# A change to a kernel

A Trainium2 kernel in raw Bass. Each change is traced through the code before it is run; then its result is given, and at the end why.

## The inputs

From the reference program:

~~~python
D_MODEL = 1024
BATCH = 1
SEQ = 256
DEPTH = 2
DEC_BATCH = 8
DEC_SEQ = 1
PAST_LEN = 2048
PAGE_SIZE = 128
N_META = 16
NH_M = 4
DH_M = 128
W_M = NH_M * DH_M
MLSTM_CHUNK = 128
C_CONV = 512
CONV_W = 31
H_A = 8
KV_A = 2
DH_A = 64
ROT_DIM = DH_A // 4
ROPE_THETA = 500000.0
WINDOW = 128
ATTN_BLOCK = WINDOW
D_FF = 2816
FFN_CONV_W = 3
IN_SIZES = (W_M, W_M, W_M, NH_M, NH_M, W_M, C_CONV, C_CONV, H_A * DH_A, KV_A * DH_A, KV_A * DH_A, 3 * D_MODEL)
IN_COLS = sum(IN_SIZES)
RMS_EPS = 1e-6
LN_EPS = 1e-5
kernel_name = "hybrid_mlstm_conformer_swa_step"
_drawn_inputs = setup_inputs
def setup_inputs(seed: int = 0) -> dict:
    key = jax.random.key(seed)
    ks = list(jax.random.split(key, 40))
    def nrm(shape, scale):
        return scale * jax.random.normal(ks.pop(), shape, jnp.float32)
    wb = min(WINDOW, PAST_LEN)
    d = {}
    d['x_prompt'] = nrm((BATCH, SEQ, D_MODEL), 1.0)
    d['x_sample'] = nrm((DEC_BATCH, DEC_SEQ, D_MODEL), 1.0)
    d['state_mlstm_c'] = nrm((DEPTH, DEC_BATCH, NH_M, DH_M, DH_M), 0.05)
    d['state_mlstm_n'] = nrm((DEPTH, DEC_BATCH, NH_M, DH_M), 0.1)
    d['state_mlstm_m'] = nrm((DEPTH, DEC_BATCH, NH_M), 1.0)
    d['state_conv'] = nrm((DEPTH, DEC_BATCH, CONV_W - 1, C_CONV), 0.5)
    d['cache_swa_k'] = nrm((DEPTH, DEC_BATCH, wb, KV_A, DH_A), 1.0)
    d['cache_swa_v'] = nrm((DEPTH, DEC_BATCH, wb, KV_A, DH_A), 1.0)
    d['state_ffn_conv'] = nrm((DEPTH, DEC_BATCH, FFN_CONV_W - 1, D_FF), 1.0)
    d['meta_tokens'] = nrm((N_META, D_MODEL), 1.0)
    d['norm1_g'] = 1.0 + nrm((DEPTH, D_MODEL), 0.02)
    d['w_in'] = nrm((DEPTH, D_MODEL, IN_COLS), D_MODEL ** -0.5)
    d['b_igate'] = nrm((DEPTH, NH_M), 0.1)
    d['b_fgate'] = 3.0 + nrm((DEPTH, NH_M), 0.5)
    d['w_mlstm_out'] = nrm((DEPTH, W_M, D_MODEL), W_M ** -0.5)
    d['w_dconv'] = nrm((DEPTH, CONV_W, C_CONV), CONV_W ** -0.5)
    d['b_dconv'] = nrm((DEPTH, C_CONV), 0.02)
    d['ln_conv_g'] = 1.0 + nrm((DEPTH, C_CONV), 0.02)
    d['ln_conv_b'] = nrm((DEPTH, C_CONV), 0.02)
    d['w_conv_out'] = nrm((DEPTH, C_CONV, D_MODEL), C_CONV ** -0.5)
    d['attn_sinks'] = nrm((DEPTH, H_A), 0.5)
    d['w_attn_out'] = nrm((DEPTH, H_A * DH_A, D_MODEL), (H_A * DH_A) ** -0.5)
    d['b_merge'] = nrm((DEPTH, 3 * D_MODEL), 0.02)
    d['w_out'] = nrm((DEPTH, D_MODEL, D_MODEL), D_MODEL ** -0.5)
    d['norm2_g'] = 1.0 + nrm((DEPTH, D_MODEL), 0.02)
    d['w_ffn_gate'] = nrm((DEPTH, D_MODEL, D_FF), D_MODEL ** -0.5)
    d['w_ffn_up'] = nrm((DEPTH, D_MODEL, D_FF), D_MODEL ** -0.5)
    d['w_ffn_conv'] = nrm((DEPTH, FFN_CONV_W, D_FF), FFN_CONV_W ** -0.5)
    d['b_ffn_conv'] = nrm((DEPTH, D_FF), 0.02)
    d['w_ffn_down'] = nrm((DEPTH, D_FF, D_MODEL), D_FF ** -0.5)
    d['final_norm_g'] = 1.0 + nrm((D_MODEL,), 0.02)
    return d
def setup_inputs(seed=0):
    import zlib
    import numpy as np
    out = dict(_drawn_inputs(seed))
    spreads = {}
    factors = {'attn_sinks': 5.553, 'b_merge': 3.838, 'final_norm_g': 2.797}
    for name, (base, spread) in spreads.items():
        noise = np.random.default_rng([zlib.crc32(name.encode()), seed]).standard_normal(out[name].shape)
        drawn = base * np.exp(spread * noise) if base else spread * noise
        out[name] = __import__('jax').numpy.asarray(drawn.astype(out[name].dtype))
    for name, factor in factors.items():
        out[name] = (out[name] * factor).astype(out[name].dtype)
    return out
~~~

## The kernel

This version passes the check below. Parts that the changes do not touch are left out, as marked.

~~~python
from contextlib import ExitStack
import numpy as np
import concourse.bass as bass
from concourse import mybir
F32 = mybir.dt.float32
F32R = mybir.dt.float32r
ALU = mybir.AluOpType
ACT = mybir.ActivationFunctionType
AX = mybir.AxisListType
P = 128
D_MODEL = 1024
SEQ = 256
DEPTH = 2
NS = 8
PAST_LEN = 2048
N_META = 16
# ... lines 17 to 24 left out
R_A = H_A // KV_A
DH_A = 64
ROT_DIM = DH_A // 4
# ... lines 28 to 34 left out
T = NP + NS
KD = D_MODEL // P
KC = C_CONV // P
KF = D_FF // P
BLOCKS = [(0, 128), (128, 128), (256, 16)]
# ... lines 40 to 52 left out
_at = 0
for _name, _w in CONST_WIDTHS:
# ... lines 55 to 62 stand in the diff
_at = 0
for _block in VEC_ROWS:
    for _name, _w in _block:
# ... lines 66 to 72 stand in the diff
        a, b = CONST_AT[name]
        return c[:, a:b]
    part("ident")[:] = np.eye(P)
    part("ones")[:] = 1.0
    half = ROT_DIM // 2
# ... lines 78 to 106 left out
    def add(kind, i, nk, ncol, tiles, k0=0):
        out.append((kind, i, nk, ncol, tiles, k0))
    for kind, count in (("glub", 4), ("glua", 4), ("ka", 1), ("va", 1), ("qa", 4)):
# ... lines 110 to 112 left out
    for kind, count in (("km", 4), ("vm", 4), ("qm", 4), ("o", 4), ("g", 24)):
        for i in range(count):
            add(kind, i, KD, P, [(kind, i)])
    for kind in ("yc", "yb", "ya"):
# ... lines 117 to 129 left out
PIECES = weight_pieces()
N_PIECES = len(PIECES)
SLOTS = 6
AHEAD = 4
# ... lines 134 to 136 left out
STEP = {(p[0], p[1]): n for n, p in reversed(list(enumerate(PIECES)))}
RUNS = [(n, kind, t) for n, p in enumerate(PIECES) for kind, t in p[4]]
N_RUNS = len(RUNS)
RUNS_THROUGH = [sum(1 for r in RUNS if r[0] <= n) for n in range(N_PIECES)]
LAST_RUN = {(kind, t): r for r, (n, kind, t) in enumerate(RUNS)}
FIRST_RUN = {(kind, t): r for r, (n, kind, t) in reversed(list(enumerate(RUNS)))}
TILES = sorted(LAST_RUN, key=lambda k: LAST_RUN[k])
TILE_NO = {k: i for i, k in enumerate(TILES)}
# ... lines 145 to 151 left out
for _n in range(N_PIECES):
# ... lines 153 to 156 left out
CONV_FROM, CONV_TO = 8, 51
# ... lines 158 to 166 left out
def dve_share(n):
# ... lines 168 to 179 stand in the diff
Y_BLOCKS = [(N_META, P), (N_META + P, P), (NP, NS)]
def program(nc, ins, outs):
    (x_prompt, x_sample, state_c, state_n, state_m, state_conv, cache_k, cache_v, state_ffn, meta, norm1_g, w_in,
     b_igate, b_fgate, w_mlstm_out, w_dconv, b_dconv, ln_g, ln_b, w_conv_out, attn_sinks, w_attn_out, b_merge,
     w_out, norm2_g, w_ffn_gate, w_ffn_up, w_ffn_conv, b_ffn_conv, w_ffn_down, final_g, consts) = ins
    (y_prompt, y_sample, p_c, p_n, p_m, p_conv, p_k, p_v, p_ffn, s_c, s_n, s_m, s_conv, s_k, s_v, s_ffn) = outs
    with ExitStack() as ctx:
        def sb(name, shape, dt=F32):
            return ctx.enter_context(nc.sbuf_tensor(name, shape, dt))
# ... lines 189 to 191 left out
        w_hi = [sb(f"w_hi{i}", [P, 1024], F32R) for i in range(SLOTS)]
        x = sb("x", [P, KD, T])
        h_hi = sb("h_hi", [P, KD, T], F32R)
# ... lines 195 to 200 stand in the diff
        small = sb("small", [P, 128])
        zone = {}
# ... lines 203 to 205 left out
        def at(name, shape, offset_floats, dt=F32):
            size = int(np.prod(shape[1:]))
            assert offset_floats + size <= arena_floats, (name, offset_floats, size)
            zone[name] = (offset_floats, offset_floats + size)
            return nc.alloc_sbuf_tensor_at(name, shape, dt, offset=arena_at + 4 * offset_floats)
        TK = KC * T
        gates = at("gates", [P, 24, T], 0)
        h_full = at("h_full", [P, KD, T], KD * T)
        rms = at("rms", [P, T], 16 * T)
        rms_inv = at("rms_inv", [P, T], 17 * T)
        x_rows = at("x_rows", [P, 3, D_MODEL], 0)
# ... lines 217 to 219 left out
        sig_b = at("sig_b", [P, KC, T], o)
# ... lines 221 to 249 left out
        zb_end = o
# ... lines 251 to 284 left out
        y_rows = at("y_rows", [P, 3, D_MODEL], 18 * T)
# ... lines 286 to 301 left out
        last_gates = at("last_gates", [P, 10, KF], zone["ml_hi"][0])
        gate_raw = at("gate_raw", [P, 2, T], zone["ml_hi"][0] + 480)
        ffn_rms = at("ffn_rms", [P, T], zone["ml_lo"][0])
# ... lines 305 to 310 stand in the diff
        n_all = small[:, 20:56]
        a_wt = small[:, 56:80].rearrange("p (b c) -> p b c", b=3)
        unit_small = [small[:, 80 + 16 * i:96 + 16 * i] for i in range(2)]
        samp_small = small[0:64, 112:120]
        ps_tile = [ctx.enter_context(nc.psum_tensor(f"ps_tile{i}", [P, 512], F32)) for i in range(3)]
        work = [ctx.enter_context(nc.psum_tensor(f"work{i}", [P, 512], F32)) for i in range(5)]
# ... lines 317 to 319 left out
        def vcol(name, i=0, n=1):
            a = VEC_AT[name][0] + i
            return vec[:, a:a + n]
        counts = {}
        def sem(name, per_layer, before=0):
            s = ctx.enter_context(nc.semaphore(name))
            counts[name] = (per_layer, before)
            return s
        def value(name, l, k):
            per_layer, before = counts[name]
            return l * per_layer + before + k
        const_in = sem("const_in", 0, 16)
        tables_in = sem("tables_in", 0, 16)
# ... lines 333 to 339 stand in the diff
        values_in = sem("values_in", 16)
        tiny_in = sem("tiny_in", 16 * 5)
        c_in = [sem(f"c_in{i}", 32) for i in range(2)]
        shifted = sem("shifted", 64)
# ... lines 344 to 353 stand in the diff
        keys_turned = sem("keys_turned", 2)
# ... lines 355 to 374 left out
        inv_spread = sem("inv_spread", 4)
# ... lines 376 to 386 stand in the diff
        log_step = sem("log_step", 3)
# ... lines 388 to 414 left out
        y_rows_half = sem("y_rows_half", 0, 6)
# ... lines 416 to 421 stand in the diff
        tap_done = sem("tap_done", KC * CONV_W)
# ... lines 423 to 451 left out
        w_split = [sem(f"w_split{i}", SPLIT_THROUGH[N_PIECES - SLOTS + i]) for i in range(SLOTS)]
# ... lines 453 to 459 left out
        ident, ones = con("ident"), con("ones")
# ... lines 461 to 470 left out
        def weight_source(l, n):
# ... lines 472 to 493 left out
            w = {"out": w_out, "gate": w_ffn_gate, "up": w_ffn_up}[kind]
            return [(whole, w[l, :, i * ncol:(i + 1) * ncol].rearrange("(k p) n -> p k n", p=P))]
# ... lines 496 to 530 stand in the diff
                    with nc.allow_non_contiguous_dma(reason="a few words"):
# ... lines 532 to 556 left out
                def store_conv():
# ... lines 558 to 560 left out
                def store_kv():
# ... lines 562 to 566 left out
                def store_m():
# ... lines 568 to 578 left out
                def store_ffn():
                    sp.wait_ge(gate_rows_ready, value("gate_rows_ready", l, 1))
                    sp.dma_start(p_ffn[l, 0].rearrange("w (c p) -> (w c) p", p=P), gate_rows[0:2 * KF, 0, :]).then_inc(stored, 16)
                    for b in range(NS):
                        half, r = divmod((b + 2) * KF, 5 * KF)
                        sp.dma_start(s_ffn[l, b, 1, :].rearrange("(c p) -> c p", p=P),
                                     gate_rows[r:r + KF, half, :]).then_inc(stored, 16)
                def stores_done():
                    sp.compute_val(value("kv_stored", l, 64))
                    sp.compute_val(value("stored", l, 16 * STORES))
                    sp.compute_val(value("runs_done", l, RUNS_THROUGH[N_PIECES - 2 - SLOTS]))
                    sp.wait_ge(conv_stored, value("conv_stored", l, 32))
                    sp.wait_ge(c_stored[0], value("c_stored0", l, 32))
# ... lines 592 to 598 stand in the diff
                         90: [shift_windows], 132: [store_ffn], N_PIECES - 2: [stores_done]}
                for n in range(N_PIECES):
                    for move in other.get(n, ()):
                        move()
                    used = RUNS_THROUGH[n - SLOTS] if n >= SLOTS else RUNS_THROUGH[n - SLOTS + N_PIECES] - N_RUNS
                    sp.wait_ge(runs_done, value("runs_done", l, used))
# ... lines 605 to 618 stand in the diff
                    pe.wait_ge(took_dve, c - 3)
                turn(work[c % 4][:, 0:P], x_rows[:, 0, c * P:(c + 1) * P], ident)
                turn(work[c % 4][:, P:2 * P], x_rows[:, 1, c * P:(c + 1) * P], ident)
                turn(work[c % 4][:, 2 * P:T], x_rows[0:T - 2 * P, 2, c * P:(c + 1) * P], ident[0:T - 2 * P, 0:T - 2 * P])\
                    .then_inc(x_turned, 1)
            def sum_squares(i, ready):
                pe.wait_ge(squared, ready)
                mm(work[0][:, 0:T], ones[:, 0:P], squares[:, 1 - i, :], start=(i == 0), stop=(i == 1), skip_group_check=True)\
                    .then_inc(squares_summed, 1)
            pe.wait_ge(took_dve, 5)
            for c in range(KD):
                pe.wait_ge(x_squared, c + 1)
                m = mm(work[0][:, 0:T], ones[:, 0:P], x_squares[:, c, :], start=(c == 0), stop=(c == KD - 1))
# ... lines 632 to 644 stand in the diff
                        m = turn(work[1][:, c0:c0 + n], vec_raw[0:n, i, :], ident[0:n, 0:n])
                        c0 += n
                    m.then_inc(vec_turned, 1)
                    for i, n in enumerate((P, P, NS * 2 * KF - 2 * P)):
                        m = turn(work[2][:, i * P:i * P + n], ffn_raw[0:n, i, :], ident[0:n, 0:n])
                    m.then_inc(vec_turned, 1)
# ... lines 651 to 653 left out
                def project(pieces):
                    runs = []
                    for n in pieces:
# ... lines 657 to 659 left out
                        lo = w_lo[n % SLOTS][:, 0:nk * ncol].rearrange("p (k n) -> p k n", k=nk)
                        for j, tile in enumerate(tiles):
# ... lines 662 to 671 left out
                            cols = slice(0, 8) if kind == "if" else slice(j * P, (j + 1) * P)
# ... lines 673 to 677 left out
                    for k in range(KD if runs else 0):
                        if pieces[0] == STEP["gate", 0] and k == 4:
                            sum_norm(0)
                        for n, out, hi, lo in runs:
                            products(n, out, hi, lo, [k], True, True, n == pieces[0])
                def products(n, out, hi, lo, ks, opens, closes, first_use):
# ... lines 684 to 692 stand in the diff
                            if n == STEP["yb", 0]:
# ... lines 694 to 715 left out
                def turn_new_conv():
                    pe.wait_ge(took_dve, value("took_dve", l, DVE_NO["glua", KC - 1] + 1))
                    pe.wait_ge(hist_ready, value("hist_ready", l, 1))
                    for c in range(KC):
                        turn(work[0][0:HIST, c * P:(c + 1) * P], u_pad[:, c, NP:NP + HIST], ident)
                        m = turn(work[3][0:NS, c * P:(c + 1) * P], u_new[:, c, :], ident)
# ... lines 722 to 728 stand in the diff
                        m.then_inc(keys_turned, 1)
                def rotate():
# ... lines 731 to 733 left out
                    for i, bank in enumerate((0, 3, 4, 1, 2)):
                        if bank == 1:
                            pe.wait_ge(keys_ready, value("keys_ready", l, 2))
                        src = qa_t[:, i, :] if i < R_A else ka_t[:, :]
# ... lines 738 to 818 left out
                def turn_ml(i):
                    t0, n = BLOCKS[i]
# ... lines 821 to 854 left out
                def outer(i):
                    h, half = divmod(i, 2)
# ... lines 857 to 924 left out
                def turn_gates():
                    pe.wait_ge(last_gate_kept, value("last_gate_kept", l, KF))
                    for half in range(2):
# ... lines 928 to 934 stand in the diff
                    if n in GROUPS:
# ... lines 936 to 990 left out
                    if n == 58:
# ... lines 992 to 1006 stand in the diff
            return w_raw[n % SLOTS][:, s], w_hi[n % SLOTS][:, s], w_lo[n % SLOTS][:, s]
        def tile_ready(eng, l, tile):
            eng.wait_ge(runs_done, value("runs_done", l, LAST_RUN[tile] + 1))
        @block.scalar
        def _(act):
            go = nc.scalar.activation
            def root_mean(w_sum, n, eps, src, dst, signal):
                act.wait_ge(*w_sum)
                go(dst, src, ACT.Sqrt, bias=eps, scale=1.0 / n).then_inc(signal, 1)
            def load_table(function, column):
                go(small[:, column:column + 1], ones[:, 0:1], function)
            act.wait_ge(const_in, 16)
            load_table(ACT.Sqrt, 118)
# ... lines 1020 to 1025 stand in the diff
                    act.wait_ge(raw_in[n % SLOTS], value(f"raw_in{n % SLOTS}", l, RAW_THROUGH[n]))
                    r, h, _ = split_views(n, 0, PIECES[n][2])
# ... lines 1028 to 1039 stand in the diff
                def take(tile):
                    kind, t = tile
                    src = ps_tile[TILE_NO[tile] % 3]
                    if kind == "gate":
                        act.wait_ge(took_dve, value("took_dve", l, DVE_NO[tile] + 1))
                        if t >= 4:
                            act.wait_ge(act_lo_ready, value("act_lo_ready", l, t - 3))
                        go(last_gates[:, :, t], gate_raw[:, t % 2, T - 10:T], ACT.Copy).then_inc(last_gate_kept, 1)
                        go(gate_buf[:, t % 4, :], gate_raw[:, t % 2, :], ACT.Identity, bias=vcol("b_ffn", t),
                           scale=vcol("w_ffn", 2 * KF + t)).then_inc(gate_first, 1)
# ... lines 1050 to 1057 stand in the diff
                        o = go(o_sig[:, t, :], src, ACT.Copy)
                    elif kind == "g":
# ... lines 1060 to 1066 left out
                    o.then_inc(took_act, 1)
                def open_gates(view, last):
# ... lines 1069 to 1077 stand in the diff
                        act.wait_ge(conv_turned, value("conv_turned", l, half + 1))
                        go(u_hist[:, 4 * half:4 * half + 4, :, :].rearrange("p b t c -> p (b t c)"), work[3 + half][:, 0:480],
                           ACT.Copy).then_inc(hist_ready, 1)
                def take_conv_rows():
                    act.wait_ge(conv_turned, value("conv_turned", l, 3))
                    go(conv_rows[:, :], work[0][0:HIST, :], ACT.Copy)
                    go(conv_rows_s[:, :], work[3][0:NS, :], ACT.Copy).then_inc(hist_ready, 1)
# ... lines 1085 to 1193 left out
                def silus(n):
                    for _, t in PIECES[n][4]:
                        act.wait_ge(gate_conv, value("gate_conv", l, 4 * t + 4))
                        go(gate_buf[:, t % 4, :], gate_buf[:, t % 4, :], ACT.Silu).then_inc(gate_silu, 1)
                def act_his(n):
                    for _, t in PIECES[n][4]:
                        act.wait_ge(took_dve, value("took_dve", l, DVE_NO["up", t] + 1))
                        go(act_hi[:, t, :], gate_buf[:, t % 4, :], ACT.Copy).then_inc(act_hi_ready, 1)
                def take_gate_rows():
# ... lines 1203 to 1210 stand in the diff
                    if n == STEP["out", 1]:
                        load_table(ACT.Sqrt, 19)
# ... lines 1213 to 1218 stand in the diff
                    if n + AHEAD < N_PIECES:
# ... lines 1220 to 1225 stand in the diff
                    if n == 6:
# ... lines 1227 to 1281 left out
                    if n == STEP["down", 1]:
# ... lines 1283 to 1291 stand in the diff
            tt = nc.gpsimd.tensor_tensor
            for i in range(6):
                pool.memset(small[:, 120 + i:121 + i], 0.0).then_inc(runs_done, 1)
            for i in range(2):
                pool.memset(small[:, 126 + i:127 + i], 0.0).then_inc(vec_turned, 1)
            with nc.gpsimd.Fori(0, DEPTH) as l:
                def split_lo(n):
                    nk, ncol = PIECES[n][2], PIECES[n][3]
                    if dve_share(n) < nk:
                        pool.wait_ge(w_hi_ready, value("w_hi_ready", l, n + 1))
                        r, h, lo = split_views(n, dve_share(n), nk)
                        tt(lo, r, h.bitcast(F32), ALU.subtract).then_inc(w_split[n % SLOTS], 1)
# ... lines 1304 to 1361 left out
                        gate_nums()
# ... lines 1363 to 1372 stand in the diff
                if c == 0:
# ... lines 1374 to 1382 left out
                dve.reciprocal(inverse[:, :], root[:, :]).then_inc(rms_inv_ready, 1)
# ... lines 1384 to 1402 stand in the diff
                def second_norm_lo(c):
# ... lines 1404 to 1407 left out
                    tt(xg_lo[:, c, :], h_full[:, c, :], xg_hi[:, c, :].bitcast(F32), ALU.subtract).then_inc(h_lo_ready, 1)
                def take(tile):
# ... lines 1410 to 1413 left out
                    src = bank[:, 0:T]
# ... lines 1415 to 1426 left out
                    elif kind in ("yb", "ya"):
# ... lines 1428 to 1430 left out
                        else:
                            dve.wait_ge(took_dve, value("took_dve", l, DVE_NO["yc", KD - 1] + 1))
                        o = tt(prod[:, t % 2, :], src, gates[:, (KD if kind == "yb" else 0) + t, :], ALU.mult)
                    elif kind in ("out", "down"):
                        tt(x[:, t, :], x[:, t, :], src, ALU.add).then_inc(took_dve, 1)
                        dve.wait_ge(took_dve, value("took_dve", l, DVE_NO[tile] + 1))
                        if kind == "out":
# ... lines 1438 to 1443 stand in the diff
                        buf = gate_buf[:, t % 4, :]
# ... lines 1445 to 1448 left out
                        tt(raw_gate, src, ffn_rms_inv[:, :], ALU.mult).then_inc(took_dve, 1)
                        dve.wait_ge(gate_first, value("gate_first", l, t + 1))
                        stt(buf[:, NP:T], hist[:, :, 0, t], vcol("w_ffn", t), buf[:, NP:T], ALU.mult, ALU.add).then_inc(gate_conv, 1)
                        stt(buf[:, 1:NP], raw_gate[:, 0:NP - 1], vcol("w_ffn", KF + t), buf[:, 1:NP], ALU.mult, ALU.add).then_inc(gate_conv, 1)
# ... lines 1453 to 1461 left out
                    if kind in ("yb", "ya"):
                        dve.wait_ge(took_dve, value("took_dve", l, DVE_NO[tile] + 1))
                        tt(merged[:, t, :], merged[:, t, :], prod[:, t % 2, :], ALU.add).then_inc(merged_ready, 1)
                def taps(first, count):
                    for i in range(first, min(first + count, KC * CONV_W)):
                        tap, c = divmod(i, KC)
                        w, dst, src = vcol("w_dconv", i), uc[:, c, 0:NP], u_pad[:, c, tap:tap + NP]
                        if tap == 0:
# ... lines 1470 to 1476 stand in the diff
                            stt(dst, src, w, dst, ALU.mult, ALU.add).then_inc(tap_done, 1)
                def conv_sample():
# ... lines 1479 to 1481 left out
                    tt(flat, flat, vcol("w_dconv", 0, 120).unsqueeze(1).to_broadcast([P, NS, 120]), ALU.mult).then_inc(hist_sum, 1)
# ... lines 1483 to 1636 left out
                def add_outer(i):
                    h, half = divmod(i, 2)
# ... lines 1639 to 1662 left out
                def divide_nums():
# ... lines 1664 to 1667 left out
                    for h in range(NH_M):
                        dve.wait_ge(ml_hi_ready, value("ml_hi_ready", l, h + 1))
                        tt(ml_lo[:, h, :], num_all[:, h, :], ml_hi[:, h, :].bitcast(F32), ALU.subtract).then_inc(ml_lo_ready, 1)
                def merged_los(n):
                    for kind, t in PIECES[n][4]:
                        dve.wait_ge(merged_hi_ready, value("merged_hi_ready", l, t + 1))
                        tt(h_lo[:, t, :], merged[:, t, :], h_hi[:, t, :].bitcast(F32), ALU.subtract).then_inc(merged_lo_ready, 1)
                def act_los(n):
# ... lines 1676 to 1683 stand in the diff
                for n in range(N_PIECES):
                    kind = PIECES[n][0]
                    if n == STEP["gate", 0]:
# ... lines 1687 to 1692 stand in the diff
                    if n == 17:
# ... lines 1694 to 1742 left out
                    taps(sum(TAPS_AT[:n]), TAPS_AT[n])
# ... lines 1744 to 1750 stand in the diff
          "w_out", "norm2_g", "w_ffn_gate", "w_ffn_up", "w_ffn_conv", "b_ffn_conv", "w_ffn_down", "final_norm_g"]
# ... lines 1752 to 1755 left out
def kernel(**inputs):
# ... lines 1757 to 1763 left out
    for name, a in arrays.items():
        ins.append(nc.dram_tensor(name, a.shape, F32, kind="ExternalInput").ap())
    for i, shape in enumerate(OUTPUTS):
        outs.append(nc.dram_tensor(f"out_{i}", shape, F32, kind="ExternalOutput").ap())
# ... lines 1768 to 1770 left out
~~~

## The check

Each version is built for the chip and then run in the instruction-level simulator with its race detector on. The run must end, and the outputs must be finite and agree with the reference within bounds. A version can fail by a data race, a semaphore race, a deadlock, NaN or inf, wrong values, a read of memory that it has not written, or a refusal by the build. The simulator fills memory that was never written with NaN and refuses most reads of bytes that still belong to an earlier tile.

## Change 1, to the kernel above

~~~diff
--- before.py
+++ after.py
@@ -55,8 +55,8 @@
     CONST_AT[_name] = (_at, _at + _w)
     _at += _w
 CONST_COLS = _at
-VEC_ROWS = [[("norm1", 8), ("norm2", 8), ("b_merge", 24), ("b_dconv", 4), ("ln_g", 4), ("ln_b", 4),
-             ("state_n", 32), ("final", 8)],
+VEC_ROWS = [[("norm2", 8), ("b_merge", 24), ("b_dconv", 4), ("ln_g", 4), ("ln_b", 4),
+             ("state_n", 32)],
             [("b_ffn", 22), ("w_ffn", 66)],
             [("w_dconv", 124)]]
 VEC_AT = {}
@@ -66,7 +66,8 @@
         VEC_AT[_name] = (_at, _at + _w)
         _at += _w
 VEC_COLS = _at
-VEC_DMAS = sum(len(b) for b in VEC_ROWS) - 1
+VEC_DMAS = sum(len(b) for b in VEC_ROWS)
+GAINS = KD * (DEPTH + 1)
 def constants():
     c = np.zeros((P, CONST_COLS), np.float32)
     def part(name):
@@ -168,12 +169,14 @@
     nk, ncol = PIECES[n][2:4]
     if ncol == 8:
         return nk
-    busy = CONV_FROM + AHEAD <= n < CONV_TO or STEP["out", 0] + AHEAD <= n < STEP["gate", 0] + AHEAD
+    if n < 2:
+        return 0
+    busy = CONV_FROM + AHEAD <= n < STEP["gate", 0] + AHEAD
     return nk - (nk * (6 if busy else 4)) // 8
 SPLIT_THROUGH = []
 for _n, _p in enumerate(PIECES):
     _old = SPLIT_THROUGH[_n - SLOTS] if _n >= SLOTS else 0
-    SPLIT_THROUGH.append(_old + 1 + (dve_share(_n) < _p[2]))
+    SPLIT_THROUGH.append(_old + (dve_share(_n) > 0) + (dve_share(_n) < _p[2]))
 MASKS_THROUGH = [1, 2, 4, 6, 8, 10]
 PT_THROUGH = [1, 2, 4, 6, 8, 10]
 STORES = 2 + 1 + 2 + 1 + NS
@@ -195,6 +198,7 @@
         h_lo = sb("h_lo", [P, KD, T], F32R)
         const = sb("const", [P, CONST_COLS])
         vec_raw = sb("vec_raw", [P, 3, P])
+        gains = sb("gains", [P, GAINS])
         vec = sb("vec", [P, VEC_COLS])
         ffn_raw = sb("ffn_raw", [P, 3, P])
         ffn_hist = sb("ffn_hist", [P, NS * 2 * KF])
@@ -305,6 +309,8 @@
         ffn_rms_inv = at("ffn_rms_inv", [P, T], zone["ml_lo"][0] + T)
         xg_hi = at("xg_hi", [P, KD, T], zone["km_t"][0], F32R)
         xg_lo = at("xg_lo", [P, KD, T], zone["c_head0"][0], F32R)
+        xg = at("xg", [P, KD, T], zone["xg_lo"][1])
+        assert zone["xg"][1] <= zb_end
         gate_rows = at("gate_rows", [110, 2, P], zone["ml_hi"][0] + 224)
         sink_b, sink_s, bias_if = small[:, 0:8], small[0:64, 8:9], small[0:8, 9:10]
         m_old, cm_last = small[0:4, 10:18], small[0:4, 18:19]
@@ -333,7 +339,7 @@
         x_in = sem("x_in", 0, 16 * 5)
         raw_in = [sem(f"raw_in{i}", RAW_THROUGH[N_PIECES - SLOTS + i]) for i in range(SLOTS)]
         vec_in = sem("vec_in", 16 * VEC_DMAS)
-        norm_in = sem("norm_in", 16)
+        gains_in = sem("gains_in", 0, 32)
         ffn_in = sem("ffn_in", 32)
         conv_in = sem("conv_in", 16)
         keys_in = sem("keys_in", 16)
@@ -344,10 +350,11 @@
         conv_stored = sem("conv_stored", 32)
         kv_stored = sem("kv_stored", 64)
         stored = sem("stored", 16 * STORES)
-        y_stored = sem("y_stored", 0, 32)
+        y_stored = sem("y_stored", 0, 64)
         c_stored = [sem(f"c_stored{i}", 32) for i in range(2)]
         runs_done = sem("runs_done", N_RUNS, 6)
-        vec_turned = sem("vec_turned", 3, 2)
+        gains_turned = sem("gains_turned", 0, 1)
+        vec_turned = sem("vec_turned", 2, 2)
         x_turned = sem("x_turned", 0, KD)
         squares_summed = sem("squares_summed", 4, 2)
         conv_turned = sem("conv_turned", 3)
@@ -376,11 +383,12 @@
         gates_turned = sem("gates_turned", 1)
         y_turned = sem("y_turned", 0, 6)
         took_act = sem("took_act", len(ACT_NO))
+        xg_hi_ready = sem("xg_hi_ready", KD, KD)
         x_squared = sem("x_squared", 0, KD)
         w_hi_ready = sem("w_hi_ready", N_PIECES)
         rms_ready = sem("rms_ready", 2)
         h_hi_ready = sem("h_hi_ready", 2 * KD)
-        vec_ready = sem("vec_ready", 3)
+        vec_ready = sem("vec_ready", 2)
         hist_ready = sem("hist_ready", 3)
         keys_ready = sem("keys_ready", 2)
         kv_ready = sem("kv_ready", 2)
@@ -416,6 +424,10 @@
         took_dve = sem("took_dve", len(DVE_NO), KD)
         squared = sem("squared", 2 * SQ_STEPS)
         rms_inv_ready = sem("rms_inv_ready", 2)
+        xg_ready = sem("xg_ready", KD, KD)
+        xg_lo_ready = sem("xg_lo_ready", KD, KD)
+        gains_ready = sem("gains_ready", 0, 1)
+        glub_scaled = sem("glub_scaled", 3)
         h_ready = sem("h_ready", 2 * KD)
         h_lo_ready = sem("h_lo_ready", 2 * KD)
         pad_zero = sem("pad_zero", 1)
@@ -496,35 +508,34 @@
         @block.sync
         def _(sp):
             sp.dma_start(const[:, 0:2 * P], consts[:, 0:2 * P]).then_inc(const_in, 16)
+            sp.dma_start(vec_raw[0:KD * DEPTH, 0, :], norm1_g.rearrange("l (r p) -> (l r) p", p=P)).then_inc(gains_in, 16)
+            sp.dma_start(vec_raw[KD * DEPTH:GAINS, 0, :], final_g.rearrange("(r p) -> r p", p=P)).then_inc(gains_in, 16)
             sp.dma_start(x_rows[0:N_META, 0, :], meta).then_inc(x_in, 16)
             sp.dma_start(x_rows[N_META:P, 0, :], x_prompt[0, 0:P - N_META, :]).then_inc(x_in, 16)
             sp.dma_start(x_rows[:, 1, :], x_prompt[0, P - N_META:2 * P - N_META, :]).then_inc(x_in, 16)
             sp.dma_start(x_rows[0:N_META, 2, :], x_prompt[0, SEQ - N_META:SEQ, :]).then_inc(x_in, 16)
             sp.dma_start(x_rows[N_META:N_META + NS, 2, :], x_sample[:, 0, :]).then_inc(x_in, 16)
             with nc.sync.Fori(0, DEPTH) as l:
-                def load_norm():
+                def load_vectors():
                     sp.wait_ge(vec_turned, value("vec_turned", l, 0))
-                    sp.dma_start(vec_raw[0:KD, 0, :], norm1_g[l].rearrange("(r p) -> r p", p=P)).then_inc(norm_in, 16)
-                def load_vectors():
                     sources = {
                         "norm2": norm2_g[l].rearrange("(r p) -> r p", p=P),
                         "b_merge": b_merge[l].rearrange("(r p) -> r p", p=P), "b_dconv": b_dconv[l].rearrange("(r p) -> r p", p=P),
                         "ln_g": ln_g[l].rearrange("(r p) -> r p", p=P), "ln_b": ln_b[l].rearrange("(r p) -> r p", p=P),
-                        "state_n": state_n[l].rearrange("b h p -> (b h) p"), "final": final_g.rearrange("(r p) -> r p", p=P),
+                        "state_n": state_n[l].rearrange("b h p -> (b h) p"),
                         "b_ffn": b_ffn_conv[l].rearrange("(r p) -> r p", p=P),
                         "w_ffn": w_ffn_conv[l].rearrange("t (r p) -> (t r) p", p=P),
                         "w_dconv": w_dconv[l].rearrange("t (r p) -> (t r) p", p=P)}
                     for i, rows in enumerate(VEC_ROWS):
                         r0 = 0
                         for name, n in rows:
-                            if name != "norm1":
-                                sp.dma_start(vec_raw[r0:r0 + n, i, :], sources[name]).then_inc(vec_in, 16)
+                            sp.dma_start(vec_raw[r0:r0 + n, i, :], sources[name]).then_inc(vec_in, 16)
                             r0 += n
                     hist = state_ffn[l].rearrange("b w (c p) -> (b w c) p", p=P)
                     sp.dma_start(ffn_raw[:, 0:2, :], hist[0:2 * P].rearrange("(i p) c -> p i c", p=P)).then_inc(ffn_in, 16)
                     sp.dma_start(ffn_raw[0:NS * 2 * KF - 2 * P, 2, :], hist[2 * P:NS * 2 * KF]).then_inc(ffn_in, 16)
                 def load_states():
-                    sp.wait_ge(runs_done, value("runs_done", l, 0))
+                    sp.wait_ge(runs_done, value("runs_done", l, RUNS_THROUGH[2]))
                     sp.dma_start(conv_raw[:, :, :], state_conv[l].rearrange("b t (c p) -> (t c) b p", p=P)).then_inc(conv_in, 16)
                     sp.dma_start(cache_k_rows[:, :, :], cache_k[l].rearrange("b t g d -> t b (g d)")).then_inc(keys_in, 16)
                     sp.dma_start(cache_v_rows[:, :, :], cache_v[l].rearrange("b t g d -> t b (g d)")).then_inc(values_in, 16)
@@ -592,7 +603,7 @@
                     sp.wait_ge(c_stored[1], value("c_stored1", l, 32))
                     sp.wait_ge(kv_stored, value("kv_stored", l, 64))
                     sp.wait_ge(stored, value("stored", l, 16 * STORES))
-                other = {0: [load_norm], 3: [load_vectors], 6: [load_states], 14: [store_conv], 24: [store_kv], 28: [store_m],
+                other = {3: [load_vectors], 8: [load_states], 14: [store_conv], 24: [store_kv], 28: [store_m],
                          43: [lambda: load_c(0), lambda: load_c(1)],
                          50: [lambda: store_c(0)], 52: [lambda: load_c(2), lambda: store_c(1)], 54: [lambda: load_c(3)],
                          57: [lambda: store_c(2)], 59: [lambda: store_c(3)], 60: [store_c_prompt], 64: [store_n],
@@ -605,14 +616,19 @@
                     for dst, src in weight_source(l, n):
                         sp.dma_start(dst, src).then_inc(raw_in[n % SLOTS], 16)
             sp.wait_ge(shifted, value("shifted", DEPTH, 0))
-            sp.wait_ge(y_rows_half, 6)
-            sp.dma_start(y_prompt[0].rearrange("(i p) d -> p i d", p=P), y_rows[:, 0:2, :]).then_inc(y_stored, 16)
-            sp.dma_start(y_sample[:, 0, :], y_rows[0:NS, 2, :]).then_inc(y_stored, 16)
-            sp.wait_ge(y_stored, 32)
+            for half in range(2):
+                cols = slice(half * 512, (half + 1) * 512)
+                sp.wait_ge(y_rows_half, 3 * half + 2)
+                sp.dma_start(y_prompt[0, :, cols].rearrange("(i p) d -> p i d", p=P), y_rows[:, 0:2, cols]).then_inc(y_stored, 16)
+                sp.wait_ge(y_rows_half, 3 * half + 3)
+                sp.dma_start(y_sample[:, 0, cols], y_rows[0:NS, 2, cols]).then_inc(y_stored, 16)
+            sp.wait_ge(y_stored, 64)
         @block.tensor
         def _(pe):
             mm, turn = nc.tensor.matmul, nc.tensor.transpose
             pe.wait_ge(const_in, 16)
+            pe.wait_ge(gains_in, 32)
+            turn(ps_tile[2][:, 0:GAINS], vec_raw[0:GAINS, 0, :], ident[0:GAINS, 0:GAINS]).then_inc(gains_turned, 1)
             pe.wait_ge(x_in, 16 * 5)
             for c in range(KD):
                 if c >= 4:
@@ -632,13 +648,9 @@
                 if c >= KD - 2:
                     m.then_inc(squares_summed, 1)
             with nc.tensor.Fori(0, DEPTH) as l:
-                def turn_norm():
-                    pe.wait_ge(norm_in, value("norm_in", l, 16))
-                    mm(work[1][:, 0:KD], vec_raw[0:KD, 0, :], ident[0:KD, 0:KD], start=True, stop=True).then_inc(vec_turned, 1)
                 def turn_vectors():
                     pe.wait_ge(vec_in, value("vec_in", l, 16 * VEC_DMAS))
                     pe.wait_ge(ffn_in, value("ffn_in", l, 32))
-                    pe.wait_ge(vec_ready, value("vec_ready", l, 1))
                     c0 = 0
                     for i, rows in enumerate(VEC_ROWS):
                         n = sum(w for _, w in rows)
@@ -684,9 +696,13 @@
                     kind, i, nk, ncol, tiles, k0 = PIECES[n]
                     a_hi, a_lo = {"yb": (conv_hi, conv_lo), "yc": (att_hi, att_lo), "ya": (ml_hi, ml_lo),
                                   "down": (act_hi, act_lo), "gate": (xg_hi, xg_lo), "up": (xg_hi, xg_lo)}.get(kind, (h_hi, h_lo))
+                    if n < 3:
+                        a_hi, a_lo = xg_hi, xg_lo
                     for k in ks:
                         if first_use:
                             if n == 0:
+                                pe.wait_ge(xg_lo_ready, value("xg_lo_ready", l, k + 1 - KD))
+                            if n == 3:
                                 pe.wait_ge(h_lo_ready, value("h_lo_ready", l, k + 1))
                             if n == STEP["gate", 0]:
                                 pe.wait_ge(h_lo_ready, value("h_lo_ready", l, KD + k + 1))
@@ -722,7 +738,7 @@
                     m.then_inc(conv_turned, 1)
                 def turn_keys():
                     pe.wait_ge(keys_in, value("keys_in", l, 16))
-                    pe.wait_ge(vec_ready, value("vec_ready", l, 3))
+                    pe.wait_ge(vec_ready, value("vec_ready", l, 2))
                     for half in range(2):
                         for b in range(4):
                             m = turn(work[1 + half][:, b * P:(b + 1) * P], cache_k_rows[:, 4 * half + b, :], ident)
@@ -928,7 +944,6 @@
                         m = turn(work[1][0:110, half * P:(half + 1) * P],
                                  last_gates[:, 5 * half:5 * half + 5, :].rearrange("p t c -> p (t c)"), ident)
                     m.then_inc(gates_turned, 1)
-                turn_norm()
                 for n in range(N_PIECES):
                     if n in SCORES_AT[1:]:
                         pe.wait_ge(masked, value("masked", l, MASKS_THROUGH[SCORES_AT.index(n) - 1]))
@@ -992,15 +1007,16 @@
                         spread_inverse()
                     if n == STEP["down", 1]:
                         turn_gates()
-            for i, (t0, n) in enumerate(Y_BLOCKS):
-                for half in range(2):
-                    j = 2 * i + half
-                    if j >= 4:
-                        pe.wait_ge(y_rows_half, j - 3)
-                    for c in range(4):
+            for j in range(6):
+                half, i = divmod(j, 3)
+                t0, n = Y_BLOCKS[i]
+                if j >= 4:
+                    pe.wait_ge(y_rows_half, j - 3)
+                for c in range(4):
+                    if i == 0:
                         pe.wait_ge(h_ready, value("h_ready", DEPTH, 4 * half + c + 1))
-                        m = turn(work[1 + j % 4][0:n, c * P:(c + 1) * P], h_full[:, 4 * half + c, t0:t0 + n], ident)
-                    m.then_inc(y_turned, 1)
+                    m = turn(work[1 + j % 4][0:n, c * P:(c + 1) * P], h_full[:, 4 * half + c, t0:t0 + n], ident)
+                m.then_inc(y_turned, 1)
         def split_views(n, k0, k1):
             ncol = PIECES[n][3]
             s = slice(k0 * ncol, k1 * ncol)
@@ -1020,6 +1036,8 @@
             for c in range(KD):
                 act.wait_ge(took_dve, c + 1)
                 go(x_squares[:, c, :], x[:, c, :], ACT.Square).then_inc(x_squared, 1)
+                act.wait_ge(xg_ready, c + 1)
+                go(xg_hi[:, c, :], xg[:, c, :], ACT.Copy).then_inc(xg_hi_ready, 1)
             act.dma_start(const[:, 2 * P:CONST_COLS], consts[:, 2 * P:CONST_COLS]).then_inc(tables_in, 16)
             with nc.scalar.Fori(0, DEPTH) as l:
                 def split_hi(n):
@@ -1028,12 +1046,12 @@
                     go(h, r, ACT.Copy).then_inc(w_hi_ready, 1)
                 def first_norm():
                     root_mean((squares_summed, value("squares_summed", l, 0)), D_MODEL, RMS_EPS, work[0][:, 0:T], rms[:, :], rms_ready)
-                    act.wait_ge(vec_turned, value("vec_turned", l, 1))
-                    go(vec[:, 0:KD], work[1][:, 0:KD], ACT.Copy).then_inc(vec_ready, 1)
-                    split_hi(2)
                     for c in range(KD):
                         act.wait_ge(h_ready, value("h_ready", l, c + 1))
                         go(h_hi[:, c, :], h_full[:, c, :], ACT.Copy).then_inc(h_hi_ready, 1)
+                def next_norm_hi(c):
+                    act.wait_ge(xg_ready, value("xg_ready", l, c + 1))
+                    go(xg_hi[:, c, :], xg[:, c, :], ACT.Copy).then_inc(xg_hi_ready, 1)
                 def second_norm_hi(c):
                     act.wait_ge(h_ready, value("h_ready", l, KD + c + 1))
                     go(xg_hi[:, c, :], h_full[:, c, :], ACT.Copy).then_inc(h_hi_ready, 1)
@@ -1050,8 +1068,12 @@
                         return
                     if tile not in ACT_NO:
                         return
-                    tile_ready(act, l, tile)
                     src = src[:, 0:T]
+                    if kind == "glub" and t < 3:
+                        src = sig_b[:, t, :]
+                        act.wait_ge(glub_scaled, value("glub_scaled", l, t + 1))
+                    else:
+                        tile_ready(act, l, tile)
                     if kind == "glub":
                         o = go(sig_b[:, t, :], src, ACT.Sigmoid)
                     elif kind == "o":
@@ -1069,9 +1091,9 @@
                     act.wait_ge(took_act, value("took_act", l, ACT_NO[last] + 1))
                     go(view, view, ACT.Sigmoid).then_inc(gates_open, 1)
                 def take_vectors():
+                    act.wait_ge(vec_turned, value("vec_turned", l, 1))
+                    go(vec[:, :], work[1][:, 0:VEC_COLS], ACT.Copy).then_inc(vec_ready, 1)
                     act.wait_ge(vec_turned, value("vec_turned", l, 2))
-                    go(vec[:, KD:VEC_COLS], work[1][:, KD:VEC_COLS], ACT.Copy).then_inc(vec_ready, 1)
-                    act.wait_ge(vec_turned, value("vec_turned", l, 3))
                     go(ffn_hist[:, :], work[2][:, 0:NS * 2 * KF], ACT.Copy).then_inc(vec_ready, 1)
                 def take_history():
                     for half in range(2):
@@ -1203,8 +1225,8 @@
                     act.wait_ge(gates_turned, value("gates_turned", l, 1))
                     go(gate_rows[:, :, :].rearrange("p i c -> p (i c)"), work[1][0:110, 0:2 * P], ACT.Copy).then_inc(gate_rows_ready, 1)
                 load_table(ACT.Sqrt, 119)
-                split_hi(0)
-                split_hi(1)
+                for n in range(3):
+                    split_hi(n)
                 first_norm()
                 split_hi(3)
                 for n in range(N_PIECES):
@@ -1213,6 +1235,7 @@
                     if n == STEP["gate", 0]:
                         root_mean((squares_summed, value("squares_summed", l, 2)), D_MODEL, RMS_EPS, work[0][:, 0:T], ffn_rms[:, :],
                                   rms_ready)
+                        load_table(ACT.Silu, 119)
                     for tile in PIECES[n][4]:
                         if LAST_RUN[tile] < RUNS_THROUGH[n]:
                             take(tile)
@@ -1220,6 +1243,8 @@
                         split_hi(n + AHEAD)
                     if PIECES[n][0] == "out":
                         second_norm_hi(PIECES[n][1])
+                    if PIECES[n][0] == "down" and LAST_RUN[PIECES[n][4][0]] < RUNS_THROUGH[n]:
+                        next_norm_hi(PIECES[n][1])
                     kind = PIECES[n][0]
                     if n == 4:
                         take_vectors()
@@ -1283,9 +1308,10 @@
                         take_gate_rows()
             root_mean((squares_summed, value("squares_summed", DEPTH, 0)), D_MODEL, RMS_EPS, work[0][:, 0:T], rms[:, :], rms_ready)
             for j in range(6):
-                n = Y_BLOCKS[j // 2][1]
+                half, i = divmod(j, 3)
+                n = Y_BLOCKS[i][1]
                 act.wait_ge(y_turned, j + 1)
-                o = go(y_rows[0:n, j // 2, (j % 2) * 512:(j % 2 + 1) * 512], work[1 + j % 4][0:n, :], ACT.Copy)
+                o = go(y_rows[0:n, i, half * 512:(half + 1) * 512], work[1 + j % 4][0:n, :], ACT.Copy)
                 o.then_inc(y_rows_half, 1)
         @block.gpsimd
         def _(pool):
@@ -1363,10 +1389,20 @@
         @block.vector
         def _(dve):
             tt, ts, stt = nc.vector.tensor_tensor, nc.vector.tensor_scalar, nc.vector.scalar_tensor_tensor
-            dve.wait_ge(const_in, 16)
+            def next_norm_lo(c, hi_ready):
+                dve.wait_ge(xg_hi_ready, hi_ready)
+                tt(xg_lo[:, c, :], xg[:, c, :], xg_hi[:, c, :].bitcast(F32), ALU.subtract).then_inc(xg_lo_ready, 1)
+            dve.wait_ge(gains_turned, 1)
+            dve.tensor_copy(gains[:, :], ps_tile[2][:, 0:GAINS]).then_inc(gains_ready, 1)
+            dve.wait_ge(gains_ready, 1)
             for c in range(KD):
                 dve.wait_ge(x_turned, c + 1)
                 dve.tensor_copy(x[:, c, :], work[c % 4][:, 0:T]).then_inc(took_dve, 1)
+                dve.wait_ge(took_dve, c + 1)
+                ts(xg[:, c, :], x[:, c, :], gains[:, c:c + 1], None, ALU.mult).then_inc(xg_ready, 1)
+                if c >= 1:
+                    next_norm_lo(c - 1, c)
+            next_norm_lo(KD - 1, KD)
             def square(c, l, k):
                 done = SQ_STEPS * (k - 1)
                 dst = squares[:, 1 if c == 0 else 0, :]
@@ -1384,19 +1420,18 @@
             with nc.vector.Fori(0, DEPTH) as l:
                 def split_lo(n):
                     nk, ncol = PIECES[n][2], PIECES[n][3]
-                    dve.wait_ge(w_hi_ready, value("w_hi_ready", l, n + 1))
-                    r, h, lo = split_views(n, 0, dve_share(n))
-                    tt(lo, r, h.bitcast(F32), ALU.subtract).then_inc(w_split[n % SLOTS], 1)
+                    if dve_share(n) > 0:
+                        dve.wait_ge(w_hi_ready, value("w_hi_ready", l, n + 1))
+                        r, h, lo = split_views(n, 0, dve_share(n))
+                        tt(lo, r, h.bitcast(F32), ALU.subtract).then_inc(w_split[n % SLOTS], 1)
                 def first_norm():
                     inverse_root(value("rms_ready", l, 1), rms, rms_inv)
-                    split_lo(2)
                     dve.wait_ge(rms_inv_ready, value("rms_inv_ready", l, 1))
-                    dve.wait_ge(vec_ready, value("vec_ready", l, 1))
                     def lo(c):
                         dve.wait_ge(h_hi_ready, value("h_hi_ready", l, c + 1))
                         tt(h_lo[:, c, :], h_full[:, c, :], h_hi[:, c, :].bitcast(F32), ALU.subtract).then_inc(h_lo_ready, 1)
                     for c in range(KD):
-                        stt(h_full[:, c, :], x[:, c, :], vcol("norm1", c), rms_inv[:, :], ALU.mult, ALU.mult).then_inc(h_ready, 1)
+                        tt(h_full[:, c, :], xg[:, c, :], rms_inv[:, :], ALU.mult).then_inc(h_ready, 1)
                         if c >= 1:
                             lo(c - 1)
                     lo(KD - 1)
@@ -1438,6 +1473,13 @@
                             ts(h_full[:, t, :], x[:, t, :], vcol("norm2", t), None, ALU.mult).then_inc(h_ready, 1)
                             if t >= 1:
                                 second_norm_lo(t - 1)
+                        else:
+                            gain = gains[:, bass.ds(l * KD + (KD + t), 1)]
+                            ts(xg[:, t, :], x[:, t, :], gain, None, ALU.mult).then_inc(xg_ready, 1)
+                            if t >= 1:
+                                next_norm_lo(t - 1, value("xg_hi_ready", l, t))
+                            if t == KD - 1:
+                                next_norm_lo(t, value("xg_hi_ready", l, t + 1))
                         square(t, l, 1 if kind == "out" else 2)
                         return
                     elif kind == "gate":
@@ -1470,7 +1512,7 @@
                             if c == 0:
                                 dve.wait_ge(took_dve, value("took_dve", l, DVE_NO["glua", KC - 1] + 1))
                                 dve.wait_ge(pad_zero, value("pad_zero", l, 1))
-                                dve.wait_ge(vec_ready, value("vec_ready", l, 2))
+                                dve.wait_ge(vec_ready, value("vec_ready", l, 1))
                             ts(dst, src, w, vcol("b_dconv", c), ALU.mult, ALU.add).then_inc(tap_done, 1)
                         else:
                             dve.wait_ge(tap_done, value("tap_done", l, i - KC + 1))
@@ -1676,8 +1718,7 @@
                     for _, t in PIECES[n][4]:
                         dve.wait_ge(act_hi_ready, value("act_hi_ready", l, t + 1))
                         tt(act_lo[:, t, :], gate_buf[:, t % 4, :], act_hi[:, t, :].bitcast(F32), ALU.subtract).then_inc(act_lo_ready, 1)
-                split_lo(0)
-                split_lo(1)
+                split_lo(2)
                 first_norm()
                 split_lo(3)
                 nc.vector.memset(u_pad[:, :, 0:HIST], 0.0).then_inc(pad_zero, 1)
@@ -1687,6 +1728,9 @@
                         second_norm_lo(KD - 1)
                         inverse_root(value("rms_ready", l, 2), ffn_rms, ffn_rms_inv)
                         dve.wait_ge(rms_inv_ready, value("rms_inv_ready", l, 2))
+                    if n < 3:
+                        tile_ready(dve, l, ("glub", n))
+                        tt(sig_b[:, n, :], ps_tile[n % 3][:, 0:T], rms_inv[:, :], ALU.mult).then_inc(glub_scaled, 1)
                     for tile in PIECES[n][4]:
                         if LAST_RUN[tile] < RUNS_THROUGH[n]:
                             take(tile)
@@ -1744,7 +1788,7 @@
             inverse_root(value("rms_ready", DEPTH, 1), rms, rms_inv)
             dve.wait_ge(rms_inv_ready, value("rms_inv_ready", DEPTH, 1))
             for c in range(KD):
-                stt(h_full[:, c, :], x[:, c, :], vcol("final", c), rms_inv[:, :], ALU.mult, ALU.mult).then_inc(h_ready, 1)
+                tt(h_full[:, c, :], xg[:, c, :], rms_inv[:, :], ALU.mult).then_inc(h_ready, 1)
 INPUTS = ["x_prompt", "x_sample", "state_mlstm_c", "state_mlstm_n", "state_mlstm_m", "state_conv", "cache_swa_k",
           "cache_swa_v", "state_ffn_conv", "meta_tokens", "norm1_g", "w_in", "b_igate", "b_fgate", "w_mlstm_out",
           "w_dconv", "b_dconv", "ln_conv_g", "ln_conv_b", "w_conv_out", "attn_sinks", "w_attn_out", "b_merge",
~~~

### Trace

1. Hunks in order.
- VEC_ROWS loses norm1 and final; VEC_DMAS and GAINS change.
- dve_share gives 0 for n < 2; SPLIT_THROUGH follows it.
- New SBUF `gains` [128, 24]; new arena buffer `xg` after `xg_lo`.
- Semaphores: norm_in goes; gains_in, gains_turned, xg_ready, xg_hi_ready, xg_lo_ready, gains_ready and glub_scaled come; vec_turned and vec_ready drop to 2 a layer; y_stored becomes 64.
- SP: two gain DMAs into `vec_raw`, load_norm removed, load_states moved to 8, output stored in halves.
- PE: gains turned into ps_tile[2], turn_norm removed, pieces 0 to 2 read xg_hi/xg_lo, final turns reordered.
- ACT: xg_hi copies, glub tiles 0 to 2 taken from sig_b, a Silu table load, output order.
- DVE: gains copy, xg products and residues, glub scaling, h_full from xg.

2. Counts. Row block 0 now holds 8+24+4+4+4+32 = 76 rows, the others 88 and 124, all within 128. VEC_DMAS = 6+2+1 = 9, and load_vectors issues one DMA a name, 9 in all. vec_turned gets two increments a layer from turn_vectors, matching `sem("vec_turned", 2, 2)`. take_vectors waits for 1 and 2 and raises vec_ready twice, and the later waits ask for 1 or 2. These agree.

3. Weight splitting. For n = 0 and 1 the DVE skips and the pool takes all of nk, one increment. For an ordinary piece both engines increment, two. The new formula counts exactly those terms. DVE calls split_lo(2) and split_lo(3) before its loop; ACT calls split_hi for 0, 1, 2, then 3. No missing increment appears.

4. The xg chain in the prologue. DVE waits took_dve c+1, writes xg[c] and raises xg_ready; ACT waits xg_ready c+1 and writes xg_hi[c]; DVE then waits xg_hi_ready and writes xg_lo[c]. PE at n = 0 waits `value("xg_lo_ready", l, k + 1 - KD)` = 8l + 8 + k + 1 - 8, so 1 for l = 0, k = 0 and 16 for l = 1, k = 7. Layer 0's down tiles raise the counts from 8 to 16. The last xg_lo is issued at t = 7. No cycle arises.

5. The gains column. In layer l the index is 8l + 8 + t, at most 8 + 8 + 7 = 23, inside 24 columns. Rows 0 to 15 of the turned block hold norm1 for both layers and rows 16 to 23 hold final, so layer 1's down uses final. The read as a scalar follows `dve.wait_ge(gains_ready, 1)`; the Trainium skill's vector page measured stale scalar reads between two consecutive DVE ops with no semaphore. That part is sound.

6. ps_tile[2] holds the turned gains first. Its next writer is the glub run of piece 2, on PE after the n = 0 wait on xg_lo_ready. DVE raises that only after its own wait on gains_ready, so the copy has finished. Bank reuse is ordered.

7. glub tiles 0 to 2. DVE waits tile_ready, writes sig_b[n] = ps_tile[n] * rms_inv and raises glub_scaled; ACT waits glub_scaled n+1, applies Sigmoid in place and raises took_act. PE's bank reuse through took_act therefore follows the DVE read. The rms_inv read follows the rms_inv_ready wait in first_norm. Scaling the product column by column equals scaling the activations.

8. vec_raw: who orders its second write in layer 0? The first writers are `sp.dma_start(vec_raw[0:KD * DEPTH, 0, :], ...)` and the final_g DMA into rows 16 to 23. The reader is `turn(ps_tile[2][:, 0:GAINS], vec_raw[0:GAINS, 0, :], ...)` on PE after const_in 16 and gains_in 32. The second writer is load_vectors at n = 3: norm2 into rows 0 to 7 and b_merge into rows 8 to 31 of block 0, the same bytes.

9. The guard is `sp.wait_ge(vec_turned, value("vec_turned", l, 0))`. For l = 0 that is 0*2 + 2 + 0 = 2. The pool's two starting memsets, `.then_inc(vec_turned, 1)` for i in 0 and 1, supply exactly 2 with no wait before them. The gains turn raises gains_turned instead, for which only DVE waits. So the guard passes without any knowledge of the turn.

10. Could another SP wait before n = 3 supply the order? Before the loop SP only issues DMAs. At n = 0, 1, 2 it waits runs_done for value(0, used), with used = RUNS_THROUGH[n - 6 + N_PIECES] - N_RUNS, at most 0, so the target is at most 6. The pool's six starting memsets meet that. SP never waits on gains_in, and weight loads into fresh slots wait for nothing else. Nothing transitively covers the turn.

11. Therefore in layer 0 the norm2 and b_merge DMAs are unordered with the PE read, and with the gain DMAs' own writes. The DMA page of the Trainium skill says that two DMAs on one queue are not ordered and only the completion semaphore orders them. In layer 1 the target is 4, which layer 0's turn_vectors supplies; the hole is in layer 0 only.

12. Remaining places. Final turns: j = 4 reuses work[1] after y_rows_half 1, j = 5 reuses work[2] after 2, as the ACT order fills them. SP waits 2, 3, 5, 6, each after the ACT copies it stores. y_stored reaches 4 * 16 = 64. The overlap of xg with load_states' buffers rests on omitted offsets; those lines are left out.

13. Weighing. The arithmetic, counts and xg chain hold. The one broken edge is the reuse of vec_raw: a PE read and earlier DMA writes against load_vectors' writes, with a guard already met by the pool's memsets. It is present on every schedule as a missing order, and is met in the first layer's opening. Had timing gone badly, the gains would also be wrong, but the race detector should report first. The forecast is a data race on vec_raw.

Verdict before the run: it fails with a data race (chance of passing: 8 in 100).

### Result

The version failed with a data race.

~~~text
RaceCondition: Single-core race (core 0)
WRITE(vec_raw) without proper synchronization with prior op READ(vec_raw) which is PE instruction #1, but this WRITE is only synchronized with PE instructions through #0. The current op is SDMA packets on HWDGE queue of SP (qSPDynamicHW) engines 0,1,2,3,4,5,6,7 (#11 on engine 0).
Prior Instruction I-1460 :  PE Matmult wait:S[gains_in]>=32 out=[dt.float32@ps_tile2_set:[[512, 128], [1, 24]]] in=[dt.float32@const_set:[[2480, 24], [1, 24]], dt.float32@vec_raw_set:[[384, 24], [1, 128]]] start_tensor_calc=True stop_tensor_calc=True is_transpose=True tile_size=(32, 128) tile_position=(0, 0)  update:S[gains_turned]++1
Current Instruction I-187 :  SP DMACopy out=[dt.float32@vec_raw_set:[[384, 8], [1, 128]], R64[SP_bcreg0_lo:SP_bcreg0_hi]] in=[dt.float32@in_norm2_g_set:R[SP_tmp_185][[128, 8], [1, 128]], R64[SP_bcreg0_lo:SP_bcreg0_hi]] queue=qSPDynamicHW mode=Copy oob_is_err=True cce_op=AluOpType.bypass single_packet=False ant_dge_precooked=True  update:S[vec_in]+=16
~~~

## Trying a fix

Steps 8 to 11 found this fault. The READ is PE instruction #1, the gains turn I-1460, which raises `gains_turned`. The WRITE is I-187, the `norm2` load, ordered only through PE #0. SP must wait for `gains_turned`. Likely the same slip: `load_states` may overwrite `xg`, and `RUNS_THROUGH[2]` omits `first_norm`'s reads.

~~~diff
--- before.py
+++ after.py
@@ -518,4 +518,5 @@
             with nc.sync.Fori(0, DEPTH) as l:
                 def load_vectors():
+                    sp.wait_ge(gains_turned, 1)
                     sp.wait_ge(vec_turned, value("vec_turned", l, 0))
                     sources = {
@@ -536,5 +537,5 @@
                     sp.dma_start(ffn_raw[0:NS * 2 * KF - 2 * P, 2, :], hist[2 * P:NS * 2 * KF]).then_inc(ffn_in, 16)
                 def load_states():
-                    sp.wait_ge(runs_done, value("runs_done", l, RUNS_THROUGH[2]))
+                    sp.wait_ge(runs_done, value("runs_done", l, RUNS_THROUGH[3]))
                     sp.dma_start(conv_raw[:, :, :], state_conv[l].rearrange("b t (c p) -> (t c) b p", p=P)).then_inc(conv_in, 16)
                     sp.dma_start(cache_k_rows[:, :, :], cache_k[l].rearrange("b t g d -> t b (g d)")).then_inc(keys_in, 16)
~~~

`gains_turned` reaches 1 after the turn, which itself follows `gains_in` 32, so both the read and the gain DMAs precede the `norm2` and `b_merge` writes. It stays at 1, so layer 1 passes too. Piece 3 waits for `h_lo_ready`, hence for the `xg` reads, and its weights are already loaded when `load_states` waits at 8. A deadlock looks unlikely; another arena overlap that the first race hid is the main risk. Chance of passing: 73 in 100.

The patched version passed the check.

The patched version was not run on a chip. When `load_states` waits at 8, SP has issued the loads of piece 3 but has not waited for them to land; that they are issued is enough for the argument against a deadlock. The `gains_turned` wait cures the fault on `vec_raw` and keeps the change. The `RUNS_THROUGH[3]` wait rests on a guess at left-out offsets and was not tested alone, so it is not proven needed. It gives up a possible overlap of the `load_states` DMAs with piece 3, and may be more order than needed.

## Why change 1 failed

A staging buffer that another engine reads may be rewritten only behind a wait that cannot pass before that read is done; this follows because the engines are unsynchronized. Before the change the early reader, `turn_norm`, took rows 0 to 7, and `load_vectors` skipped `norm1`, so it wrote none of them. The two pool memsets could stand in for a reader in layer 0, because none came before `load_norm`.

The missing order is real on a chip: norm2 or b_merge rows could replace gains before the turn reads them.

The trace in hindsight. The forecast was right, and by the true cause. Steps 8 to 10 decided it. Recounted: 76 rows, VEC_DMAS 9, the target 2 in layer 0 and 4 in layer 1, and `y_stored` 64 all hold. Step 11 also set the `norm2` writes against the gain DMAs' own writes; the message names only the PE read, and ordering after that read, which waits for `gains_in` 32, covers those as well. Step 12 left the overlap of `xg` with the buffers of `load_states` to omitted offsets. The patched version passes, but with a later wait in `load_states`, so its run does not show whether the two overlap or whether the earlier target would have been enough.

To carry over. When a change adds an early reader of a staging buffer with its own semaphore, check that the next writer's wait depends on that reader, and not on start-up increments that some other engine gives freely.
